# A change to a kernel

A Trainium2 kernel in Tile. Each change is traced through the code before it is run; then its result is given, and at the end why.

## The inputs

From the reference program:

~~~python
D_MODEL = 1024
BATCH = 1
SEQ = 512
DEPTH = 2
GRID_W = 64
CTX_LEN = 256
N_MIXERS = 2
N_ATTN_LAYERS = (DEPTH + N_MIXERS - 1) // N_MIXERS
N_RET_LAYERS = DEPTH // N_MIXERS
HEAD_DIM = 64
N_HEADS = D_MODEL // HEAD_DIM
N_KV_HEADS = N_HEADS // 4
GQA_GROUP = N_HEADS // N_KV_HEADS
WINDOW = 128
ATTN_BLOCK = 128
ATTN_PROJ = (N_HEADS + 2 * N_KV_HEADS) * HEAD_DIM
RET_HEADS = D_MODEL // 256
RET_QK_DIM = D_MODEL // RET_HEADS
RET_V_DIM = 2 * D_MODEL // RET_HEADS
RET_VWIDTH = 2 * D_MODEL
RET_CHUNK = 128
RET_PROJ = 2 * D_MODEL + 2 * RET_VWIDTH
D_FF = -(-8 * D_MODEL // (3 * 256)) * 256
ROPE_BASE = 10000.0
EPS = 1e-6
NEG_INF = -1e30
kernel_name = 'hybrid_swa_sink_retention_dit'
_drawn_inputs = setup_inputs
def setup_inputs(seed: int = 0) -> dict:
    key = jax.random.key(seed)
    ks = jax.random.split(key, 19)
    f32 = jnp.float32
    def nrm(k, shape, scale):
        return jax.random.normal(k, shape, f32) * scale
    gamma = 1.0 - 2.0 ** (-5.0 - np.arange(RET_HEADS))
    decay_init = jnp.asarray(np.log(gamma / (1.0 - gamma)), dtype=f32)
    return {
        'x': nrm(ks[0], (BATCH, SEQ, D_MODEL), 1.0),
        'c': nrm(ks[1], (BATCH, D_MODEL), 1.0),
        'ctx': nrm(ks[2], (BATCH, CTX_LEN, D_MODEL), 1.0),
        'c_ctx': nrm(ks[3], (D_MODEL,), 1.0),
        'ada_w': nrm(ks[4], (DEPTH, D_MODEL, 6 * D_MODEL), 0.5 * D_MODEL ** -0.5),
        'ada_b': nrm(ks[5], (DEPTH, 6 * D_MODEL), 0.02),
        'norm1_g': 1.0 + nrm(ks[6], (DEPTH, D_MODEL), 0.02),
        'norm2_g': 1.0 + nrm(ks[7], (DEPTH, D_MODEL), 0.02),
        'ffn_w_in': nrm(ks[8], (DEPTH, D_MODEL, 2 * D_FF), D_MODEL ** -0.5),
        'ffn_w_out': nrm(ks[9], (DEPTH, D_FF, D_MODEL), D_FF ** -0.5),
        'attn_w_qkv': nrm(ks[10], (N_ATTN_LAYERS, D_MODEL, ATTN_PROJ), D_MODEL ** -0.5),
        'attn_q_norm': 1.0 + nrm(ks[11], (N_ATTN_LAYERS, HEAD_DIM), 0.02),
        'attn_k_norm': 1.0 + nrm(ks[12], (N_ATTN_LAYERS, HEAD_DIM), 0.02),
        'attn_sink': nrm(ks[13], (N_ATTN_LAYERS, N_HEADS), 0.5),
        'attn_w_o': nrm(ks[14], (N_ATTN_LAYERS, N_HEADS * HEAD_DIM, D_MODEL), (N_HEADS * HEAD_DIM) ** -0.5),
        'ret_w_qkvg': nrm(ks[15], (N_RET_LAYERS, D_MODEL, RET_PROJ), D_MODEL ** -0.5),
        'ret_decay_logit': decay_init[None, None, :] + nrm(ks[16], (N_RET_LAYERS, 2, RET_HEADS), 0.01),
        'ret_gn_g': 1.0 + nrm(ks[17], (N_RET_LAYERS, RET_VWIDTH), 0.02),
        'ret_w_o': nrm(ks[18], (N_RET_LAYERS, RET_VWIDTH, D_MODEL), RET_VWIDTH ** -0.5),
    }
def setup_inputs(seed=0):
    import zlib
    import numpy as np
    out = dict(_drawn_inputs(seed))
    spreads = {}
    factors = {'norm1_g': 7.681,
     'norm2_g': 6.412,
     'attn_q_norm': 8.0,
     'attn_k_norm': 8.0,
     'attn_sink': 8.0,
     'ret_gn_g': 8.0}
    for name, (base, spread) in spreads.items():
        noise = np.random.default_rng([zlib.crc32(name.encode()), seed]).standard_normal(out[name].shape)
        drawn = base * np.exp(spread * noise) if base else spread * noise
        out[name] = jnp.asarray(drawn.astype(out[name].dtype))
    for name, factor in factors.items():
        out[name] = (out[name] * factor).astype(out[name].dtype)
    return out
~~~

## The kernel

This version passes the check below. Parts that the changes do not touch are left out, as marked.

~~~python
import math
from contextlib import ExitStack
import concourse.bass as bass
import concourse.tile as tile
from concourse import mybir
from concourse._compat import with_exitstack
F32 = mybir.dt.float32
F32R = mybir.dt.float32r
BF16 = mybir.dt.bfloat16
AF = mybir.ActivationFunctionType
ALU = mybir.AluOpType
P = 128
D = 1024
KT = D // P
SX = 512
SC = 256
HD = 64
NH = 16
NKV = 4
DFF = 2816
FT = DFF // P
FFN_GROUPS = (2, 4, 4, 4, 4, 4)
RH = 4
EPS = 1e-6
UNITS_AT = (16, 18, 20)
UNITS = (4, 5, 8)
SPLIT_AT = (2, 4)
HALVES = (slice(0, 256), slice(256, 512))
C_ADAB = 0
C_G = C_ADAB + 96
C_QG = C_G + 32
C_KG = C_QG + 1
C_SINK = C_KG + 1
C_DEC = C_SINK + 16
C_GN = C_DEC + 8
C_EPS = C_GN + 16
C_C = C_EPS + 1
N_SMALL = C_C + 16
NM = 7
PRB = 7
TTB = 6
ADA_RATE = 3.5
WO_C = "ppppvvvv"
SHIFT_AT = 3
@with_exitstack
def dit_kernel(ctx, tc, xT, cT, crow, small, consts, masks, tabs0, tabs1, jtab, adaQ, adaN, adaT, wst, out):
    nc = tc.nc
    mult, add, sub = ALU.mult, ALU.add, ALU.subtract
    PSUM = bass.MemoryType.PSUM
    NTOK = (SX, SC)
    cp = ctx.enter_context(tc.tile_pool(name="cp", bufs=1, reuse_waits="tile"))
    rp = ctx.enter_context(tc.tile_pool(name="rp", bufs=1, reuse_waits="tile"))
    psJ = ctx.enter_context(tc.tile_pool(name="psJ", bufs=1, reuse_waits="tile", space=PSUM))
    def T(pool, cols, tag, bufs, dt=F32):
        return pool.tile([P, cols], dt, tag=tag, bufs=bufs, name=tag)
    def pj(n=512):
        return T(psJ, 512, "pj", 2)[:, :n]
    sm_t = cp.tile([P, N_SMALL], F32, name="small_sb")
    cst = cp.tile([P, 256], F32, name="const_sb")
    nc.sync.dma_start(sm_t, small)
    ident, bd = cst[:, 0:128], cst[:, 128:256]
    ones = cp.tile([P, P], F32, name="ones_sb")
    nc.gpsimd.memset(ones, 1.0)
    eps = sm_t[:, C_EPS:C_EPS + 1]
    mods = {(l, s): cp.tile([P, 6, 8], F32, name=f"mod{l}{s}") for l in range(2) for s in range(2)}
    acol = {(l, s, w): cp.tile([P, 8], F32, name=f"acol{l}{s}{w}")
            for l, s, w in ((0, 0, 0), (0, 1, 0), (0, 0, 1), (0, 1, 1), (1, 0, 0), (1, 1, 0), (1, 0, 1))}
    gm2 = cp.tile([P, 32], F32, name="gm2")
    nc.vector.tensor_scalar(gm2, sm_t[:, C_G:C_G + 32], -2.0, None, op0=mult)
    qk_gain = cp.tile([P, 2], F32, name="qk_gain")
    nc.vector.tensor_scalar(qk_gain[:, 0:1], sm_t[:, C_QG:C_QG + 1], -0.25, None, op0=mult)
    nc.vector.tensor_scalar(qk_gain[:, 1:2], sm_t[:, C_KG:C_KG + 1], -2.0, None, op0=mult)
    nsink = cp.tile([P, NH], F32, name="nsink")
    nc.vector.tensor_scalar(nsink, sm_t[:, C_SINK:C_SINK + NH], -1.0, None, op0=mult)
    order = mybir.DependencyInfo(mybir.DependencyClass.NoSync, mybir.DependencyReason.DATA)
    turn = {"pre": None, "lnexp": [], "silu": []}
    def after(ins, others):
        for o in others:
            tc.add_manual_dep(ins.ins, o.ins.name, order, reason="table set turn")
    def ln_exp_turn():
        pre = nc.scalar.preload_act_table_set("natural_log_exp_and_others")
        after(pre, turn["silu"])
        turn.update(pre=pre, lnexp=[], silu=[])
    def lnexp(*args, **kw):
        ins = nc.scalar.activation(*args, **kw)
        after(ins, [turn["pre"]])
        turn["lnexp"].append(ins)
    def silu(out_, in_):
        ins = nc.scalar.activation(out_, in_, AF.Silu)
        after(ins, turn["silu"][:1] or turn["lnexp"])
        turn["silu"].append(ins)
    def fold_gain(l, s, which, d0=0, d1=8):
        g0 = (2 * l + which) * 8
        nc.vector.scalar_tensor_tensor(acol[l, s, which][:, d0:d1], mods[l, s][:, 3 * which + 1, d0:d1], 1.0,
                                       gm2[:, g0 + d0:g0 + d1], add, mult)
    wpos, wsel = [0], [0]
    def w_raw(pool=None, bufs=2):
        raw = T(pool or rp, 1024, "wraw", bufs)
        nc.sync.dma_start(raw, wst[wpos[0]])
        wpos[0] += 1
        return raw
    def w_parts(pool, own=2):
        bufs = own
        if wsel[0] % (2 + own) < 2:
            pool, bufs = rp, 2
        wsel[0] += 1
        return T(pool, 1024, "whi", bufs, F32R), T(pool, 1024, "wlo", bufs, F32R)
    def next_w(pool, own=2):
        raw = w_raw()
        hi, lo = w_parts(pool, own)
        nc.scalar.copy(hi, raw)
        nc.vector.tensor_tensor(lo, raw, hi, op=sub)
        return hi, lo
    def mm3(o, w, x, first, last):
        whi, wlo = w
        xhi, xlo = x
        nc.tensor.matmul(o, whi, xhi, start=first, stop=False)
        nc.tensor.matmul(o, wlo, xhi, start=False, stop=False)
        nc.tensor.matmul(o, whi, xlo, start=False, stop=last)
    def project(w, hs, o):
        for k in range(KT):
            mm3(o, (w[0][:, k * P:(k + 1) * P], w[1][:, k * P:(k + 1) * P]), hs[k], k == 0, k == KT - 1)
    def split(t, hi, lo):
        nc.scalar.copy(hi, t)
        return nc.vector.tensor_tensor(lo, t, hi, op=sub)
    def load_stream(s):
        res = []
        if s == 0:
            for k in range(KT):
                t = T(rp, 512, "res", 12)
                nc.sync.dma_start(t, xT[:, k, :])
                res.append(t)
        else:
            for k in range(0, KT, 2):
                t = T(rp, 512, "res", 12)
                nc.sync.dma_start(t.rearrange("p (a n) -> p a n", a=2), cT[:, k:k + 2, :])
                res += [t[:, 0:SC], t[:, SC:2 * SC]]
        return res
    def t_sq(n):
        return T(rp, 512, "sq", 2)[:, :n]
    def t_hn(n):
        return T(rp, 512, "hn", 2)[:, :n]
    def t_y(s):
        return T(rp, NTOK[s], f"y{s}", 1)
    def neg_half_rstd(y, z, tot, count):
        lnexp(y, tot, AF.Ln, scale=1.0 / count, bias=eps)
        lnexp(y, y, AF.Exp, scale=-0.5)
        nc.scalar.activation(z, y, AF.Square, scale=0.5 / math.sqrt(count))
        nc.vector.scalar_tensor_tensor(z, tot, count * EPS, z, add, mult)
        nc.vector.scalar_tensor_tensor(y, z, -0.75, y, add, mult)
    ssq = [None, None]
    def add_square(s, k, t, c=slice(None), eng=nc.vector, tmp=t_sq):
        if k == 0:
            if c.start in (None, 0):
                ssq[s] = t_y(s)
            return nc.scalar.activation(ssq[s][:, c], t[:, c], AF.Square)
        sq = tmp(NTOK[s])[:, c]
        ins = nc.scalar.activation(sq, t[:, c], AF.Square)
        eng.tensor_tensor(ssq[s][:, c], ssq[s][:, c], sq, op=add)
        return ins
    def rms(s, c=slice(None), bank=pj):
        y = ssq[s][:, c]
        n = y.shape[1]
        tot = bank()[:, :n]
        nc.tensor.matmul(tot, ones, y, start=True, stop=True)
        neg_half_rstd(y, t_sq(n), tot, D)
    def h_tiles(s):
        hi = T(rp, 512, "h", 24, F32R)
        if s == 0:
            return hi, T(rp, 512, "h", 24, F32R)
        return hi[:, 0:SC], hi[:, SC:2 * SC]
    def modulate(l, s, which, k, res, h, c=slice(None), t=None):
        y = ssq[s][:, c]
        if t is None:
            t = t_hn(y.shape[1])
        nc.vector.scalar_tensor_tensor(t, res[k][:, c], acol[l, s, which][:, k:k + 1], y, mult, mult)
        hi, lo = h[0][:, c], h[1][:, c]
        b = mods[l, s][:, 3 * which, k:k + 1]
        nc.scalar.activation(hi, t, AF.Identity, bias=b)
        return nc.vector.scalar_tensor_tensor(lo, t, b, hi, add, sub)
    def norm_mod(l, s, which, res):
        h = []
        for k in range(KT):
            h.append(h_tiles(s))
            last = modulate(l, s, which, k, res, h[k])
        return h, last
    def gated_add(s, l, part, d, o, res):
        nc.vector.scalar_tensor_tensor(res[d], o, mods[l, s][:, part, d:d + 1], res[d], mult, add)
    def cond_rows(pool):
        cr = pool.tile([P, 2048], F32, name="crow_sb")
        nc.sync.dma_start(cr, crow.broadcast_to([P, 2048]))
        for i in range(2):
            silu(cr[:, i * 1024:(i + 1) * 1024], cr[:, i * 1024:(i + 1) * 1024])
        return cr
    def ada_tile(l, part, d, streams, engines, cr, pool, bufs, behind=()):
        j = part * 8 + d
        w = T(pool, 1024, "adaw", bufs)
        nc.sync.dma_start(w, adaT[l, j])
        sums = []
        for s, e in zip(streams, engines):
            col = mods[l, s][:, part, d:d + 1]
            row = cr[:, s * 1024:(s + 1) * 1024]
            bias = sm_t[:, C_ADAB + l * 48 + j:C_ADAB + l * 48 + j + 1]
            if e == "v":
                junk = T(pool, 1024, "junk", 1, BF16)
                after(nc.vector.tensor_tensor_reduce(junk, w, row, 1.0, bias, mult, add, col), behind)
            else:
                nc.gpsimd.tensor_tensor(w, w, row, op=mult)
                def add_up(col=col, bias=bias):
                    ins = nc.scalar.activation(w, w, AF.Copy, accum_out=col)
                    nc.gpsimd.tensor_tensor(col, col, bias, op=add)
                    return ins
                sums.append(add_up)
        return sums
    A = ExitStack()
    psA = A.enter_context(tc.tile_pool(name="psA", bufs=1, reuse_waits="tile", space=PSUM))
    hp = A.enter_context(tc.tile_pool(name="hA", bufs=1, reuse_waits="tile"))
    pT = lambda: T(psA, 512, "pT", 2)
    pO = lambda: T(psA, 512, "pO", 1)
    nc.sync.dma_start(cst, consts)
    ccol = cp.tile([P, 8, 32], F32, name="ccol")
    nc.vector.memset(ccol, 0.0)
    silu(ccol[:, :, 0:2], sm_t[:, C_C:C_C + 16].rearrange("p (k s) -> p k s", s=2))
    ln_exp_turn()
    def ada_unit(u):
        part, d0 = u // 2, u % 2 * 4
        o = pj()[:, 0:P]
        for kk in range(4):
            w = T(rp, 1024, "wraw", 2)
            nc.sync.dma_start(w, adaN[u, kk])
            for a in range(2):
                for j in range(4):
# ... lines 233 to 236 left out
        nc.scalar.copy(rows, o)
        t = pj()[:, 0:P]
        nc.tensor.transpose(t, rows, ident)
        tv = t.rearrange("p (j c) -> p c j", c=32)
        for s in range(2):
            nc.vector.tensor_tensor(mods[0, s][:, part, d0:d0 + 4], tv[:, s, :],
                                    sm_t[:, C_ADAB + 4 * u:C_ADAB + 4 * u + 4], op=add)
    def ada_quarter_load(q):
        w = []
        for i in range(4):
            w.append(T(st_p, 1024, "adan", 8))
            nc.sync.dma_start(w[i], adaQ[q, i // 2, i % 2])
        return w
    def ada_quarter(q, w):
        o = pT()[:, 0:256]
        for part in range(2):
            for k2 in range(4):
                for j in range(4):
                    k = 2 * k2 + j // 2
                    c0 = (k % 4) * 256 + j % 2 * P
                    nc.tensor.matmul(o[32 * j:32 * j + 32, part * P:(part + 1) * P], ccol[:, k, :],
                                     w[2 * part + k // 4][:, c0:c0 + P], start=k2 == 0, stop=k2 == 3)
        rows = T(cp, 256, "rows", 2)
        nc.scalar.copy(rows, o)
        t = pT()[:, 0:256]
        for part in range(2):
            nc.tensor.transpose(t[:, part * P:(part + 1) * P], rows[:, part * P:(part + 1) * P], ident)
        tv = t.rearrange("p (f h d c) -> p c h f d", f=2, h=2, d=2)
        bias = sm_t[:, C_ADAB:C_ADAB + 16].rearrange("p (f d) -> p f d", f=2)[:, :, 2 * q:2 * q + 2]
        for s in range(2):
            col = mods[0, s][:, 0:2, 2 * q:2 * q + 2]
            nc.vector.tensor_tensor(col, tv[:, s, 0], bias, op=add)
            nc.vector.tensor_tensor(col, tv[:, s, 1], col, op=add)
            fold_gain(0, s, 0, 2 * q, 2 * q + 2)
    akv = A.enter_context(tc.tile_pool(name="akv", bufs=1, reuse_waits="tile"))
    psS = ExitStack()
    ps_v = psS.enter_context(tc.tile_pool(name="psS", bufs=1, reuse_waits="tile", space=PSUM))
    St = ExitStack()
    st_p = St.enter_context(tc.tile_pool(name="st", bufs=1, reuse_waits="tile"))
    h = [[], []]
    raw = []
    def load_w(pool, tag, bufs):
        raw.append(T(pool, 1024, tag, bufs))
        nc.sync.dma_start(raw[-1], wst[wpos[0]])
        wpos[0] += 1
    def split_w(pool):
        w = raw[len(wkv)]
        wkv.append((T(pool, 1024, "whi", 2, F32R), T(pool, 1024, "wlo", 2, F32R)))
        split(w, *wkv[-1])
    wkv = []
    res0 = [load_stream(0), None]
    wq = [ada_quarter_load(0)]
    load_w(rp, "wraw", 2)
    load_w(rp, "wraw", 2)
    load_w(st_p, "adan", 8)
    wq.append(ada_quarter_load(1))
    res0[1] = load_stream(1)
    load_w(st_p, "adan", 8)
    wq += [ada_quarter_load(2), ada_quarter_load(3)]
    rope0 = T(akv, 1024, "rope0", 1)
    nc.sync.dma_start(rope0.rearrange("p (a n) -> p a n", a=2), tabs0)
    mask = T(akv, NM * P, "mask", 1, BF16)
    mtmp = [t_hn(min(4, NM - i) * P) for i in range(0, NM, 4)]
    for i, mt in enumerate(mtmp):
        nc.sync.dma_start(mt, masks[:, 4 * i * P:4 * i * P + mt.shape[1]])
    kvx = [pj(), pj()]
    kvc = pO()
    kvv = [T(ps_v, 512, "kvv", 3) for _ in range(3)]
    def squares0(s):
        for k in range(KT):
            add_square(s, k, res0[s][k], tmp=(t_sq, lambda n: T(st_p, SC, "sc", 2)[:, :n])[s])
    def stats0(s):
        squares0(s)
        rms(s, bank=pT)
    def hidden0(s, *ks):
        y, ts = ssq[s], []
        for k in ks:
            h[s].append(h_tiles(s))
            ts.append(T(st_p, 512, "hs", 3)[:, :NTOK[s]])
            nc.vector.scalar_tensor_tensor(ts[-1], res0[s][k], acol[0, s, 0][:, k:k + 1], y, mult, mult)
            nc.scalar.activation(h[s][k][0], ts[-1], AF.Identity, bias=mods[0, s][:, 0, k:k + 1])
        for k, t in zip(ks, ts):
            nc.vector.scalar_tensor_tensor(h[s][k][1], t, mods[0, s][:, 0, k:k + 1], h[s][k][0], add, sub)
    def keys(s, q):
        for j in range(2):
            o = kvx[j] if s == 0 else kvc[:, j * SC:(j + 1) * SC]
            for k in (2 * q, 2 * q + 1):
                ws = slice(k * P, (k + 1) * P)
                (whi, wlo), (xhi, xlo) = wkv[j], h[s][k]
                for i, (a, b) in enumerate(((whi, xhi), (wlo, xhi), (whi, xlo))):
                    nc.tensor.matmul(o, a[:, ws], b, start=k + i == 0 and (s == 0 or j == 0),
                                     stop=k == KT - 1 and i == 2, skip_group_check=s == 1)
    def values(s, q):
        for t in ((0, 1, 2, 3), (4, 5))[s]:
            tok = slice((t - 4 * s) * P, (t - 4 * s) * P + P)
            o = kvv[t // 2][:, t % 2 * 256:t % 2 * 256 + 256]
            for k in (2 * q, 2 * q + 1):
                cs = slice((k % 4) * 256, (k % 4) * 256 + 256)
                (whi, wlo), (hi, lo) = wkv[2 + q // 2], h[s][k]
                for i, (a, b) in enumerate(((hi, whi), (hi, wlo), (lo, whi))):
                    nc.tensor.matmul(o, a[:, tok], b[:, cs], start=k + i == 0 and t % 2 == 0,
                                     stop=k == KT - 1 and i == 2, skip_group_check=True)
    with tc.manual_schedule(engines={mybir.EngineType.PE, mybir.EngineType.DVE, mybir.EngineType.Activation}):
# ... lines 340 to 350 left out
        rms(1, bank=pT)
# ... lines 352 to 374 left out
    ap = At.enter_context(tc.tile_pool(name="ap", bufs=1, reuse_waits="tile"))
# ... lines 376 to 382 left out
    def rope_key(t):
        yy = T(ap, 512, "tt", TTB)
        nc.vector.stream_shuffle(yy, t, swap16)
        nc.vector.tensor_tensor(t, t, rope0[:, 0:512], op=mult)
        nc.vector.tensor_tensor(yy, yy, rope0[:, 512:1024], op=mult)
        nc.vector.tensor_tensor(t, t, yy, op=add)
    def key_factor(i):
        tot = pT()
        nc.tensor.matmul(tot, bd, ksq[i], start=True, stop=True)
        y = T(ap, 641, "pr", PRB)[:, :512]
        neg_half_rstd(y, ksq[i], tot, HD)
        nc.vector.tensor_tensor(kn[i], kn[i], y, op=mult)
    def key_parts(e, src):
        k1, k2 = T(akv, 512, "k", 12, F32R), T(akv, 512, "k", 12, F32R)
        src = src[64 * e:64 * e + 64, :]
        nc.scalar.copy(k1[0:64, :], src)
        nc.scalar.copy(k2[64:128, :], src)
        hi_same = (k1[0:64, :], k2[64:128, :])[e]
        nc.vector.tensor_tensor(k1[64:128, :], src, hi_same, op=sub)
        nc.vector.tensor_tensor(k2[0:64, :], src, hi_same, op=sub)
        return k1, k2
    q, stats = {}, {}
    def make_q(j):
        w = next_w(ap, 1)
        qs = T(ap, 36, "qs", 4).rearrange("p (f n) -> p f n", f=3)
        sqs, o = [], [None, None]
        def part(s, k0, k1):
            if k0 == 0:
                o[s] = pj(NTOK[s])
            for k in range(k0, k1):
                mm3(o[s], (w[0][:, k * P:(k + 1) * P], w[1][:, k * P:(k + 1) * P]), h[s][k], k == 0, k == KT - 1)
# ... lines 414 to 450 left out
        def first():
            part(0, 0, 5)
        def second():
            part(0, 5, KT)
            shape(0)
            part(1, 0, 3)
        def third():
            part(1, 3, KT)
            shape(1)
# ... lines 460 to 462 left out
    with tc.manual_schedule(engines={mybir.EngineType.PE}):
# ... lines 464 to 485 left out
    psA2 = At.enter_context(tc.tile_pool(name="psA2", bufs=1, reuse_waits="tile", space=PSUM))
# ... lines 487 to 490 left out
    class Block:
        def __init__(self, g, s, b):
            self.g, self.s, self.b = g, s, b
            self.lk = list(range(max(0, b - 1), min(4, b + 2))) if s == 0 else []
            ck = [4, 5]
            self.keys = ck + self.lk if s == 0 and b == 3 else self.lk + ck
            self.pr = []
        def score(self, i):
# ... lines 499 to 533 left out
            for e in range(2):
                pt = self.pr[i - 1 + e]
                nc.gpsimd.tensor_scalar(pt[:, :n], pt[:, :n], st[:, 6 + e:7 + e], 1.0, op0=mult, op1=mult)
            if i == 3:
                self.tt = []
        def turn(self, ki):
            if ki >= len(self.keys):
                return
            tp = pT()
            for a in range(4):
                nc.tensor.transpose(tp[:, a * P:(a + 1) * P], self.pr[(0, 2, 1, 3)[a]][:, ki * P:(ki + 1) * P], ident)
            tt = T(ap, 512, "tt", TTB)
            self.last = nc.scalar.copy(tt, tp) if ki % 2 == 0 else nc.vector.tensor_copy(tt, tp)
            self.tt.append(tt)
        def output(self):
            g, s, b = self.g, self.s, self.b
            O = pO()[:, :256]
            for ki, (t, tt) in enumerate(zip(self.keys, self.tt)):
                vg = vt[t][:, g * HD:(g + 1) * HD]
                f, l = ki == 0, ki == len(self.keys) - 1
                for e in range(2):
                    ins = nc.tensor.matmul(O[64 * e:64 * e + 64, :], vg, tt[:, 256 * e:256 * e + 256], start=f, stop=l)
                    if f:
                        tc.add_manual_dep(ins.ins, self.last.ins.name, run_dep, reason="value products in one run")
# ... lines 558 to 566 left out
            if b % 2 == 0:
                o_raw[g, s, b // 2] = T(rp, 512, "res", 12)
            dst = o_raw[g, s, b // 2].rearrange("p (e b q) -> p e b q", e=2, b=2)[:, :, b % 2, :]
            nc.vector.tensor_copy(dst, O.rearrange("p (e q) -> p e q", e=2))
    def attend(g, s, b):
        blk = Block(g, s, b)
        for i in range(4):
            blk.score(i)
        for ki in range(len(blk.keys)):
            blk.turn(ki)
        blk.output()
    def split_o(g):
        for e in range(2):
            hi, lo = T(rp, 512, "h", 24, F32R), T(rp, 512, "h", 24, F32R)
            for bp in range(2):
                cs = slice(bp * 256, bp * 256 + 256)
                split(o_raw[g, 0, bp][:, e * 256:e * 256 + 256], hi[:, cs], lo[:, cs])
            o_t[0][2 * g + e] = (hi, lo)
            oc = T(rp, 512, "h", 24, F32R)
            split(o_raw[g, 1, 0][:, e * 256:e * 256 + 256], oc[:, 0:SC], oc[:, SC:])
            o_t[1][2 * g + e] = (oc[:, 0:SC], oc[:, SC:])
# ... lines 588 to 591 left out
    for e in range(2):
        kx[2 + e] = key_parts(e, kn[2])
    dec = sm_t[:, C_DEC:C_DEC + 8]
    lg = cp.tile([P, 8], F32, name="lg")
    t1 = cp.tile([P, 8], F32, name="lg_t1")
    t2 = cp.tile([P, 8], F32, name="lg_t2")
    t3 = cp.tile([P, 8], F32, name="lg_t3")
# ... lines 599 to 604 left out
    NTERM = 10
# ... lines 606 to 611 left out
    dcol = cp.tile([P, 4, RH], F32, name="dcol")
# ... lines 613 to 616 left out
    for g in range(NKV):
        for i, (s, b) in enumerate(((0, 0), (0, 1), (0, 2), (0, 3), (1, 0), (1, 1))):
            attend(g, s, b)
            if g < NKV - 1 and i in (1, 3):
                for piece in make_q(2 * g + 2 + i // 3):
                    piece()
            if 6 * g + i in UNITS_AT:
                ada_unit(UNITS[UNITS_AT.index(6 * g + i)])
            if (g, i) == SPLIT_AT:
                split_o(0)
                split_o(1)
        if g == 2:
            split_o(2)
    xr = load_stream(0)
    cres = load_stream(1)
    At.close()
    wo_p = A.enter_context(tc.tile_pool(name="wo", bufs=1, reuse_waits="tile"))
    cr = cond_rows(wo_p)
    wsel[0] = 0
    sums = []
    for d4 in range(0, KT, 4):
        w = [next_w(wo_p) for _ in range(4)]
        for s, res in ((0, xr), (1, cres)):
            for d in range(d4, d4 + 4):
                o = pj(NTOK[s])
                project(w[d - d4], o_t[s], o)
                gated_add(s, 0, 2, d, o, res)
                ins = add_square(s, d, res[d], eng=(nc.vector, nc.gpsimd)[s])
                for add_up in sums[:2]:
                    after(add_up(), [ins])
                del sums[:2]
                if s == 0:
                    for part in ((3,), (4, 3))[d // 4]:
                        sums += ada_tile(0, part, d, (0, 1), ("v", WO_C[d]), cr, wo_p, 4)
                if s == 1 and d == 4:
                    ln_exp_turn()
                    rms(0)
    assert not sums
    rms(1)
    A.close()
    def ffn(l, streams, hs, halves, extra, done, ahead=(), hm=None):
        F = ExitStack()
        psF = F.enter_context(tc.tile_pool(name="psF", bufs=1, reuse_waits="tile", space=PSUM))
        fp = F.enter_context(tc.tile_pool(name="fp", bufs=1, reuse_waits="tile"))
        count = [0]
        own = 4 if hm else 2
        sA = []
        def sums():
            q1, q2 = HALVES
            shift = mods[l, 0][:, 3]
            sh2 = T(fp, 8, "sh2", 1)
            nc.vector.tensor_tensor(sh2[:, 0:4], shift[:, 0:4], shift[:, 4:8], op=add)
            for k in range(4):
                t1, t2 = hm[k], hm[k + 4]
                nc.vector.scalar_tensor_tensor(t2[:, q2], t1[:, q2], sh2[:, k:k + 1], t2[:, q2], add, add)
                nc.vector.tensor_tensor(t1[:, q2], t1[:, q1], t1[:, q2], op=sub)
                nc.vector.scalar_tensor_tensor(t1[:, q1], t2[:, q2], shift[:, k:k + 1], t1[:, q1], sub, sub)
                nc.vector.scalar_tensor_tensor(t2[:, q1], t2[:, q1], shift[:, k + 4:k + 5], t1[:, q1], add, sub)
                for t in (t2, t1):
                    sA.append((T(fp, 512, "sA", 16, F32R), T(fp, 512, "sA", 16, F32R)))
                    split(t, *sA[-1])
        def operand_a(n):
            if isinstance(n, int):
                return lambda k: [a[:, HALVES[n % 2 if n < 3 else n == 3]] for a in sA[2 * k + (n in (2, 3))]]
            c, k0 = HALVES[n[0] == "2"], 4 * (n[1] == "2")
            return lambda k: [a[:, c] for a in hs[0][k0 + k]]
        def hidden_seven(act):
            g, u = w_raw(fp, 2), w_raw()
            b = {"11": w_parts(fp, own)}
            b["22"] = T(rp, 512, "h", 24, F32R), T(rp, 512, "h", 24, F32R)
            b["14"], b["32"] = w_parts(fp, own), w_parts(fp, own)
            l_, r_ = slice(0, 512), slice(512, 1024)
            split(g, *b["11"])
            nc.vector.tensor_tensor(g[:, l_], u[:, l_], g[:, l_], op=sub)
            split(u[:, r_], *b["22"])
            nc.vector.tensor_tensor(u[:, l_], u[:, r_], u[:, l_], op=sub)
            nc.vector.tensor_tensor(u[:, r_], u[:, r_], g[:, l_], op=sub)
            nc.vector.tensor_tensor(g[:, r_], g[:, r_], u[:, r_], op=sub)
            split(u, *b["32"])
            split(g, *b["14"])
            def product(o, a, n, c0, first):
                x = operand_a(a)
                for k in range(4):
                    ws = slice(c0 + k * P, c0 + (k + 1) * P)
                    (whi, wlo), (xhi, xlo) = (a[:, ws] for a in b[n]), x(k)
                    for i, (p, r) in enumerate(((whi, xhi), (wlo, xhi), (whi, xlo))):
                        nc.tensor.matmul(o, p, r, start=first and k + i == 0, stop=k == 3 and i == 2,
                                         skip_group_check=not first)
            X, Y, Z = (T(psF, 512, n, 2)[:, 0:SC] for n in "XYZ")
            t, up = t_hn(SX), t_sq(SX)
            e1, e2 = T(rp, 512, "res", 12), T(rp, 512, "res", 12)
            p1, z1, u2, u3 = e1[:, HALVES[0]], e1[:, HALVES[1]], e2[:, HALVES[0]], e2[:, HALVES[1]]
            product(Y, "11", "11", 0, True)
            nc.scalar.copy(p1, Y)
            product(Z, 1, "14", 0, True)
            nc.scalar.copy(z1, Z)
            product(Y, 2, "32", 512, False)
            nc.scalar.copy(u2, Y)
            product(X, "12", "11", 512, True)
            nc.vector.tensor_tensor(t[:, HALVES[0]], p1, X, op=add)
            silu(t[:, HALVES[0]], t[:, HALVES[0]])
            product(Y, 3, "32", 0, False)
            nc.scalar.copy(u3, Y)
            product(Z, 4, "22", 0, False)
            nc.vector.tensor_tensor(up[:, HALVES[0]], u2, Z, op=add)
            product(Y, "22", "14", 512, False)
            nc.vector.tensor_tensor(up[:, HALVES[1]], u3, z1, op=add)
            silu(t[:, HALVES[1]], Y)
            nc.vector.tensor_tensor(t, t, up, op=mult)
            hi, lo = T(fp, 512, "ax", 11, F32R), T(fp, 512, "ax", 11, F32R)
            split(t, hi, lo)
            act[0].append((hi, lo))
            count[0] += 1
        def hidden(act, first):
            if hm and count[0] >= 2:
                return hidden_seven(act)
            if hm and count[0] == 1:
                sums()
            w = ahead.pop(0) if ahead else [next_w(fp, own), next_w(fp, own)]
            if count[0] == SHIFT_AT:
                wsel[0] += 2
            for s, _ in streams:
                n = NTOK[s]
                if s == 0:
                    gu = None if hm else T(psF, 1024, "gu", 2)
                    hi, lo = T(fp, 512, "ax", 11, F32R), T(fp, 512, "ax", 11, F32R)
                else:
                    gu = T(psF, 512, "guc", 2)
                    hl = T(fp, 512, "ac", 6, F32R)
                    hi, lo = hl[:, 0:SC], hl[:, SC:]
                go, uo = (gu[:, 0:n], gu[:, n:2 * n]) if gu else (T(psF, 512, "X", 2), T(psF, 512, "Y", 2))
                for c in HALVES if count[0] < halves else (slice(0, n),):
                    hc = [(a[:, c], b[:, c]) for a, b in hs[s]]
                    project(w[0], hc, go[:, c])
                    project(w[1], hc, uo[:, c])
                t = (t_hn, t_sq)[s](n)
                silu(t, go)
                nc.vector.tensor_tensor(t, t, uo, op=mult)
                last = split(t, hi, lo)
                act[s].append((hi, lo))
            extra(count[0], first, fp, [last])
            count[0] += 1
        def output(act, gsz, final):
            nd = 1024 // (gsz * P)
            w = []
            def one(s, res, d):
                while len(w) * nd <= d:
                    w.append(next_w(fp, own))
                wd = w[d // nd]
                o = pj(NTOK[s])
                for k in range(gsz):
                    c0 = k * nd * P + (d % nd) * P
                    mm3(o, (wd[0][:, c0:c0 + P], wd[1][:, c0:c0 + P]), act[s][k], k == 0, k == gsz - 1)
                gated_add(s, l, 5, d, o, res)
                if final:
                    done(s, d, res[d])
            if final:
                for s, res in streams:
                    for d in range(KT):
                        one(s, res, d)
            else:
                for d in range(KT):
                    for s, res in streams:
                        one(s, res, d)
        prev = None
        for gsz in FFN_GROUPS:
            act = {s: [] for s, _ in streams}
            for f in range(gsz):
                hidden(act, f == 0)
                if f == 0 and prev is not None:
                    output(*prev, False)
            prev = (act, gsz)
        output(*prev, True)
        F.close()
    gate2 = [(0, 5, d, (0, 1)) for d in range(KT)]
    ada_q = [(1, part, d, (0, 1)) for part in (0, 1) for d in range(KT)]
    ada_q += [(1, part, d, (0,)) for part in (2, 3, 4, 5) for d in range(KT)]
    cr_f, ada_n = [None], [0]
    def ada_step(i, first, pool, behind):
        if i == 0:
            cr_f[0] = cond_rows(pool)
        for _ in range((2, 4, 2)[i] if i < 3 else 0):
            ada_tile(*gate2.pop(0), ("v", "v"), cr_f[0], pool, 2, behind)
        while not first and ada_q and ada_n[0] < ADA_RATE * (i - 2):
            l, part, d, ss = ada_q.pop(0)
            ada_n[0] += len(ss)
            ada_tile(l, part, d, ss, ("v",) * len(ss), cr_f[0], pool, 2, behind)
    def square_and_stats(s, d, t):
        add_square(s, d, t, eng=(nc.vector, nc.gpsimd)[s])
        if s == 1 and d == 1:
            ln_exp_turn()
            rms(0)
        if s == 1 and d == KT - 1:
            rms(1)
    for s in range(2):
        fold_gain(0, s, 1)
    hx, _ = norm_mod(0, 0, 1, xr)
    hc, _ = norm_mod(0, 1, 1, cres)
    ffn(0, ((0, xr), (1, cres)), (hx, hc), 0, ada_step, square_and_stats)
    for l, s, w in ((1, 0, 0), (1, 1, 0), (1, 0, 1)):
        fold_gain(l, s, w)
    wsel[0] = 0
    wq = [next_w(None), next_w(None)]
    R = ExitStack()
    psR = R.enter_context(tc.tile_pool(name="psR", bufs=1, reuse_waits="tile", space=PSUM))
    qp = R.enter_context(tc.tile_pool(name="qp", bufs=1, reuse_waits="tile"))
    pv = lambda: T(psR, 512, "pv", 2)
    h = [norm_mod(1, 0, 0, xr)[0], norm_mod(1, 1, 0, cres)[0]]
    rope1 = T(qp, 1024, "rope1", 1)
    nc.sync.dma_start(rope1.rearrange("p (a n) -> p a n", a=2), tabs1)
    cos1, sin1 = rope1[:, 0:512], rope1[:, 512:1024]
    jt = T(qp, 1152, "jt", 1)
    nc.sync.dma_start(jt, jtab)
    def rope_pair(o, tag):
        res = []
        for op, f0, f1 in ((sub, cos1, sin1), (add, sin1, cos1)):
            a, b = t_hn(SX), t_sq(SX)
            nc.vector.tensor_tensor(a, o[0], f0, op=mult)
            nc.vector.tensor_tensor(b, o[1], f1, op=mult)
            nc.gpsimd.tensor_tensor(a, a, b, op=op)
            hi, lo = T(qp, 512, tag, 4, F32R), T(qp, 512, tag, 4, F32R)
            split(a, hi, lo)
            res.append((hi, lo))
        return res
    def strips(hd):
        lf, lb = lg[:, hd:hd + 1], lg[:, 4 + hd:5 + hd]
        nlb = dcol[:, 3, hd:hd + 1]
        dx, dcx, dt_ = T(qp, 896, "dx", 1), T(qp, 640, "dcx", 1), T(qp, 640, "dt", 1)
        lnexp(dx[:, 512:896], jt[:, 128:512], AF.Exp, scale=lf)
        lnexp(dx[:, 0:384], jt[:, 0:384], AF.Exp, scale=nlb, bias=dcol[:, 2, hd:hd + 1])
        lnexp(dt_[:, 0:128], jt[:, 640:768], AF.Exp, scale=lf)
        lnexp(dt_[:, 128:256], jt[:, 768:896], AF.Exp, scale=lb)
        nc.vector.tensor_tensor(dt_[:, 0:256], dt_[:, 0:256], jt[:, 896:1152], op=mult)
        nc.vector.tensor_tensor(dx[:, 384:512], dt_[:, 0:128], dt_[:, 128:256], op=add)
        lnexp(dcx, jt[:, 0:640], AF.Exp, scale=lf, bias=dcol[:, 0, hd:hd + 1])
        lnexp(dt_, jt[:, 0:640], AF.Exp, scale=nlb, bias=dcol[:, 1, hd:hd + 1])
        nc.vector.tensor_tensor(dcx, dcx, dt_, op=add)
        return dx, dcx
    dx, dcx = strips(0)
    for hd in range(RH):
        o = []
        for i in range(2):
            w = wq[i] if hd == 0 else next_w(qp)
            oo = pj()
            project(w, h[0], oo)
            o.append(oo)
        qh = rope_pair(o, "rq")
        wk = [next_w(qp), next_w(qp)]
        o = []
        for i in range(2):
            oo = pv()
            project(wk[i], h[0], oo)
            o.append(oo)
        kh = rope_pair(o, "rk")
        kch = []
        for i in range(2):
            oo = pj()[:, :SC]
            project(wk[i], h[1], oo)
            kk = T(qp, 512, "rkc", 2, F32R)
            split(oo, kk[:, 0:SC], kk[:, SC:])
            kch.append((kk[:, 0:SC], kk[:, SC:]))
        wv = [next_w(qp) for _ in range(4)]
        acc = [T(psR, 1024, "acc", 2), T(psR, 1024, "acc", 2)]
        ov = [acc[n // 2][:, (n % 2) * 512:(n % 2) * 512 + 512] for n in range(4)]
        def scores(m):
            s = 0 if m < 4 else 1
            mm = m - 4 * s
            tok = slice(mm * P, mm * P + P)
            vo = pv()
            for k in range(KT):
                wk_ = wv[k // 2]
# ... lines 888 to 891 left out
                nc.tensor.matmul(vo, lo[:, tok], wk_[0][:, cs], start=False, stop=k == KT - 1)
            vhi, vlo = T(rp, 512, "res", 12, F32R), T(rp, 512, "res", 12, F32R)
            split(vo, vhi, vlo)
            so = pj()
            kk = kh if s == 0 else kch
            for i in range(2):
                khi, klo = kk[i]
# ... lines 899 to 901 left out
                nc.tensor.matmul(so, klo[:, tok], qhi, start=False, stop=i == 1)
            sd = T(qp, 512, "sd", 1)
            dec_ap = dx[:, 384 - 128 * mm:896 - 128 * mm] if s == 0 else dcx[:, 128 - 128 * mm:640 - 128 * mm]
            nc.vector.scalar_tensor_tensor(sd, so, 1.0 / 16.0, dec_ap, mult, mult)
            shi, slo = T(qp, 512, "ss", 4, F32R), T(qp, 512, "ss", 4, F32R)
            split(sd, shi, slo)
            return (vhi, vlo), (shi, slo)
        def accumulate(m, v, sc):
            for n in range(4):
                ns = slice(n * P, n * P + P)
                nc.tensor.matmul(ov[n], sc[0][:, ns], v[0], start=m == 0, stop=False)
                nc.tensor.matmul(ov[n], sc[0][:, ns], v[1], start=False, stop=False)
                nc.tensor.matmul(ov[n], sc[1][:, ns], v[0], start=False, stop=m == 5)
        pend = None
        for m in range(6):
            cur = scores(m)
            if pend is not None:
                accumulate(m - 1, *pend)
            pend = cur
        accumulate(5, *pend)
        if hd:
            ln_exp_turn()
        yn = []
        mv = T(qp, 24, "mv", 1)
        mean, var = mv[:, 0:8:2], mv[:, 1:8:2]
        r, z = mv[:, 8:12], mv[:, 12:16]
        for n in range(4):
            bst = T(qp, 8, "bst", 4)
            nc.vector.bn_stats(bst[:, 0:6], ov[n])
            nc.vector.bn_aggr(mv[:, 2 * n:2 * n + 2], bst[:, 0:6])
        lnexp(r, var, AF.Ln, bias=eps)
        lnexp(r, r, AF.Exp, scale=-0.5)
        nc.vector.tensor_tensor(z, r, r, op=mult)
# ... lines 935 to 937 left out
        for n in range(4):
            yt_ = T(qp, 512, "yn", 4)
            nc.vector.tensor_scalar(yt_, ov[n], mv[:, 2 * n:2 * n + 1], r[:, n:n + 1], op0=sub, op1=mult)
            yn.append(yt_)
        if hd < RH - 1:
            dx, dcx = strips(hd + 1)
        yt = []
        for e in range(4):
            w = next_w(qp)
            go = pj()
            project(w, h[0], go)
            sg = T(qp, 512, "sg", 2)
            silu(sg, go)
            tp = pv()
            for n in range(4):
                nc.tensor.transpose(tp[:, n * P:(n + 1) * P], yn[n][:, e * P:(e + 1) * P], ident)
            j = C_GN + hd * 4 + e
            nc.vector.scalar_tensor_tensor(sg, tp, sm_t[:, j:j + 1], sg, mult, mult)
            hi, lo = T(qp, 512, "yt", 8, F32R), T(qp, 512, "yt", 8, F32R)
            split(sg, hi, lo)
            yt.append((hi, lo))
        w = []
        def out_tile(d, c):
            while len(w) * 2 <= d:
                w.append(next_w(qp))
            oo = pv()[:, c]
            for k in range(4):
                c0 = k * 256 + (d % 2) * P
                mm3(oo, (w[d // 2][0][:, c0:c0 + P], w[d // 2][1][:, c0:c0 + P]),
                    (yt[k][0][:, c], yt[k][1][:, c]), k == 0, k == 3)
            nc.vector.scalar_tensor_tensor(xr[d][:, c], oo, mods[1, 0][:, 2, d:d + 1], xr[d][:, c], mult, add)
# ... lines 969 to 972 left out
        hx = [h_tiles(0) for _ in range(KT)]
        hm = [T(rp, 512, "h", 24) for _ in range(KT)]
# ... lines 975 to 983 left out
        ahead = [[next_w(None), next_w(None)]]
# ... lines 985 to 989 left out
def _cols(w, n0, n):
    return w[:, n0:n0 + n].reshape(KT, P, n).transpose(1, 0, 2).reshape(P, KT * n)
def _weight_stream(np, qkv, wo0, ffn_in, ffn_out, qkvg, wo1):
# ... lines 993 to 997 left out
    def q_tile(j):
        ch.append(_cols(qkv, 128 * j, 128))
# ... lines 1000 to 1004 left out
    for d in range(KT):
        ch.append(_cols(wo0, 128 * d, 128))
    def ffn(w_in, w_out):
        def output(f0, gsz):
            nd = 1024 // (gsz * P)
            rows = w_out[f0 * P:(f0 + gsz) * P].reshape(gsz, P, D).transpose(1, 0, 2)
            for i in range(D // (nd * P)):
                ch.append(rows[:, :, i * nd * P:(i + 1) * nd * P].reshape(P, 1024))
        f0, prev = 0, None
        for gsz in FFN_GROUPS:
            for f in range(f0, f0 + gsz):
                ch.append(_cols(w_in, 128 * f, 128))
                ch.append(_cols(w_in, DFF + 128 * f, 128))
                if f == f0 and prev is not None:
                    output(*prev)
            prev = (f0, gsz)
            f0 += gsz
        output(*prev)
    ffn(ffn_in[0], ffn_out[0])
    perm = np.concatenate([np.arange(0, 64), np.arange(128, 192), np.arange(64, 128), np.arange(192, 256)])
    for hd in range(RH):
# ... lines 1026 to 1037 left out
def _angles(np, head_dim):
    ax = head_dim // 2
    inv = (np.float32(10000.0) ** (-np.arange(0, ax, 2, dtype=np.float32) / np.float32(ax))).astype(np.float32)
    pos = np.arange(SX)
    ar = ((pos // 64).astype(np.float32)[:, None] * inv).astype(np.float64)
    ac = ((pos % 64).astype(np.float32)[:, None] * inv).astype(np.float64)
    f = np.float32
    return np.cos(ar).astype(f), np.sin(ar).astype(f), np.cos(ac).astype(f), np.sin(ac).astype(f)
# ... lines 1046 to 1058 left out
    cr, sr, cc, sc = _angles(np, 64)
# ... lines 1060 to 1062 left out
    cr, sr, cc, sc = _angles(np, 256)
# ... lines 1064 to 1096 left out
def kernel(**inputs):
# ... lines 1098 to 1103 left out
    for name, a in arrs.items():
        arrays[f"in_{name}_dram"] = a
        args.append(nc.dram_tensor(f"in_{name}_dram", a.shape, mybir.dt.from_np(a.dtype),
                                   kind="ExternalInput").ap())
    args.append(nc.dram_tensor("out_0_dram", (P, KT, SX), F32, kind="ExternalOutput").ap())
# ... lines 1109 to 1114 left out
~~~

## The check

Each version is built for the chip and then run in the instruction-level simulator with its race detector on. The run must end, and the outputs must be finite and agree with the reference within bounds. A version can fail by a data race, a semaphore race, a deadlock, NaN or inf, wrong values, a read of memory that it has not written, or a refusal by the build. The simulator fills memory that was never written with NaN and refuses most reads of bytes that still belong to an earlier tile. Tile gives a tile its slot at its first write; tiles of one tag take their slots in the order in which the code first writes them, while other ready work may be reordered; a deadlock over slots is found when the kernel is built. The race detector takes semaphore waits and drains, with what follows from them, as order. Queue order serves between TensorE's matmuls and transposes, except in the row-tile case below; on another engine it does not order a compute instruction's write after an earlier compute instruction's read, whatever the distance. It also counts as data races, when nothing orders them, two engines on one PSUM bank and 32-partition quadrant, reads included; two matmuls from different row tiles of one tiling mode into one bank and quadrant; and two Pool instructions in which different Q7 cores both read or both write the same 16 partitions, the cores being counted from each operand's start partition. A wait on an engine's compute instruction covers its earlier compute instructions. Most reads of SBUF or PSUM bytes last written under another tensor's name are refused, padding included.

## Change 1, to the kernel above

~~~diff
--- before.py
+++ after.py
@@ -22,8 +22,8 @@
 FFN_GROUPS = (2, 4, 4, 4, 4, 4)
 RH = 4
 EPS = 1e-6
-UNITS_AT = (16, 18, 20)
-UNITS = (4, 5, 8)
+UNITS_AT = (14, 16, 18, 20)
+UNITS = (4, 5, 8, 6)
 SPLIT_AT = (2, 4)
 HALVES = (slice(0, 256), slice(256, 512))
 C_ADAB = 0
@@ -40,7 +40,6 @@
 PRB = 7
 TTB = 6
 ADA_RATE = 3.5
-WO_C = "ppppvvvv"
 SHIFT_AT = 3
 @with_exitstack
 def dit_kernel(ctx, tc, xT, cT, crow, small, consts, masks, tabs0, tabs1, jtab, adaQ, adaN, adaT, wst, out):
@@ -120,6 +119,12 @@
     def project(w, hs, o):
         for k in range(KT):
             mm3(o, (w[0][:, k * P:(k + 1) * P], w[1][:, k * P:(k + 1) * P]), hs[k], k == 0, k == KT - 1)
+    def project_pair(ws, hs, os, between=None):
+        for k in range(KT):
+            for w, o in zip(ws, os):
+                mm3(o, (w[0][:, k * P:(k + 1) * P], w[1][:, k * P:(k + 1) * P]), hs[k], k == 0, k == KT - 1)
+            if k == 2 and between:
+                between()
     def split(t, hi, lo):
         nc.scalar.copy(hi, t)
         return nc.vector.tensor_tensor(lo, t, hi, op=sub)
@@ -192,26 +197,15 @@
         for i in range(2):
             silu(cr[:, i * 1024:(i + 1) * 1024], cr[:, i * 1024:(i + 1) * 1024])
         return cr
-    def ada_tile(l, part, d, streams, engines, cr, pool, bufs, behind=()):
+    def ada_tile(l, part, d, streams, cr, pool, bufs, behind=()):
         j = part * 8 + d
         w = T(pool, 1024, "adaw", bufs)
         nc.sync.dma_start(w, adaT[l, j])
-        sums = []
-        for s, e in zip(streams, engines):
-            col = mods[l, s][:, part, d:d + 1]
-            row = cr[:, s * 1024:(s + 1) * 1024]
-            bias = sm_t[:, C_ADAB + l * 48 + j:C_ADAB + l * 48 + j + 1]
-            if e == "v":
-                junk = T(pool, 1024, "junk", 1, BF16)
-                after(nc.vector.tensor_tensor_reduce(junk, w, row, 1.0, bias, mult, add, col), behind)
-            else:
-                nc.gpsimd.tensor_tensor(w, w, row, op=mult)
-                def add_up(col=col, bias=bias):
-                    ins = nc.scalar.activation(w, w, AF.Copy, accum_out=col)
-                    nc.gpsimd.tensor_tensor(col, col, bias, op=add)
-                    return ins
-                sums.append(add_up)
-        return sums
+        for s in streams:
+            junk = T(pool, 1024, "junk", 1, BF16)
+            after(nc.vector.tensor_tensor_reduce(junk, w, cr[:, s * 1024:(s + 1) * 1024], 1.0,
+                                                 sm_t[:, C_ADAB + l * 48 + j:C_ADAB + l * 48 + j + 1], mult, add,
+                                                 mods[l, s][:, part, d:d + 1]), behind)
     A = ExitStack()
     psA = A.enter_context(tc.tile_pool(name="psA", bufs=1, reuse_waits="tile", space=PSUM))
     hp = A.enter_context(tc.tile_pool(name="hA", bufs=1, reuse_waits="tile"))
@@ -633,7 +627,7 @@
     wo_p = A.enter_context(tc.tile_pool(name="wo", bufs=1, reuse_waits="tile"))
     cr = cond_rows(wo_p)
     wsel[0] = 0
-    sums = []
+    ada_wo = [(part, d) for part in (3, 4) for d in range(4, KT)]
     for d4 in range(0, KT, 4):
         w = [next_w(wo_p) for _ in range(4)]
         for s, res in ((0, xr), (1, cres)):
@@ -641,20 +635,15 @@
                 o = pj(NTOK[s])
                 project(w[d - d4], o_t[s], o)
                 gated_add(s, 0, 2, d, o, res)
-                ins = add_square(s, d, res[d], eng=(nc.vector, nc.gpsimd)[s])
-                for add_up in sums[:2]:
-                    after(add_up(), [ins])
-                del sums[:2]
-                if s == 0:
-                    for part in ((3,), (4, 3))[d // 4]:
-                        sums += ada_tile(0, part, d, (0, 1), ("v", WO_C[d]), cr, wo_p, 4)
+                add_square(s, d, res[d])
+                if ada_wo and (s or d < 4):
+                    ada_tile(0, *ada_wo.pop(0), (0, 1), cr, wo_p, 4)
                 if s == 1 and d == 4:
                     ln_exp_turn()
                     rms(0)
-    assert not sums
-    rms(1)
+    assert not ada_wo
     A.close()
-    def ffn(l, streams, hs, halves, extra, done, ahead=(), hm=None):
+    def ffn(l, streams, hs, halves, extra, done, ahead=(), hm=None, between=None):
         F = ExitStack()
         psF = F.enter_context(tc.tile_pool(name="psF", bufs=1, reuse_waits="tile", space=PSUM))
         fp = F.enter_context(tc.tile_pool(name="fp", bufs=1, reuse_waits="tile"))
@@ -728,11 +717,11 @@
             act[0].append((hi, lo))
             count[0] += 1
         def hidden(act, first):
-            if hm and count[0] >= 2:
+            if hm and count[0] >= 3:
                 return hidden_seven(act)
-            if hm and count[0] == 1:
+            w = ahead.pop(0) if ahead else [next_w(fp, own), next_w(fp, own)]
+            if hm and count[0] == 2:
                 sums()
-            w = ahead.pop(0) if ahead else [next_w(fp, own), next_w(fp, own)]
             if count[0] == SHIFT_AT:
                 wsel[0] += 2
             for s, _ in streams:
@@ -747,8 +736,11 @@
                 go, uo = (gu[:, 0:n], gu[:, n:2 * n]) if gu else (T(psF, 512, "X", 2), T(psF, 512, "Y", 2))
                 for c in HALVES if count[0] < halves else (slice(0, n),):
                     hc = [(a[:, c], b[:, c]) for a, b in hs[s]]
-                    project(w[0], hc, go[:, c])
-                    project(w[1], hc, uo[:, c])
+                    if count[0] < max(halves, 1) and s == 0:
+                        project_pair(w, hc, (go[:, c], uo[:, c]), between if count[0] == 0 else None)
+                    else:
+                        project(w[0], hc, go[:, c])
+                        project(w[1], hc, uo[:, c])
                 t = (t_hn, t_sq)[s](n)
                 silu(t, go)
                 nc.vector.tensor_tensor(t, t, uo, op=mult)
@@ -796,23 +788,24 @@
         if i == 0:
             cr_f[0] = cond_rows(pool)
         for _ in range((2, 4, 2)[i] if i < 3 else 0):
-            ada_tile(*gate2.pop(0), ("v", "v"), cr_f[0], pool, 2, behind)
+            ada_tile(*gate2.pop(0), cr_f[0], pool, 2, behind)
         while not first and ada_q and ada_n[0] < ADA_RATE * (i - 2):
             l, part, d, ss = ada_q.pop(0)
             ada_n[0] += len(ss)
-            ada_tile(l, part, d, ss, ("v",) * len(ss), cr_f[0], pool, 2, behind)
+            ada_tile(l, part, d, ss, cr_f[0], pool, 2, behind)
     def square_and_stats(s, d, t):
         add_square(s, d, t, eng=(nc.vector, nc.gpsimd)[s])
         if s == 1 and d == 1:
             ln_exp_turn()
             rms(0)
-        if s == 1 and d == KT - 1:
-            rms(1)
     for s in range(2):
         fold_gain(0, s, 1)
     hx, _ = norm_mod(0, 0, 1, xr)
-    hc, _ = norm_mod(0, 1, 1, cres)
-    ffn(0, ((0, xr), (1, cres)), (hx, hc), 0, ada_step, square_and_stats)
+    hc = []
+    def context_norm(l, which, to, bank=pj):
+        rms(1, bank=bank)
+        to += norm_mod(l, 1, which, cres)[0]
+    ffn(0, ((0, xr), (1, cres)), (hx, hc), 0, ada_step, square_and_stats, between=lambda: context_norm(0, 1, hc))
     for l, s, w in ((1, 0, 0), (1, 1, 0), (1, 0, 1)):
         fold_gain(l, s, w)
     wsel[0] = 0
@@ -821,7 +814,7 @@
     psR = R.enter_context(tc.tile_pool(name="psR", bufs=1, reuse_waits="tile", space=PSUM))
     qp = R.enter_context(tc.tile_pool(name="qp", bufs=1, reuse_waits="tile"))
     pv = lambda: T(psR, 512, "pv", 2)
-    h = [norm_mod(1, 0, 0, xr)[0], norm_mod(1, 1, 0, cres)[0]]
+    h = [norm_mod(1, 0, 0, xr)[0], []]
     rope1 = T(qp, 1024, "rope1", 1)
     nc.sync.dma_start(rope1.rearrange("p (a n) -> p a n", a=2), tabs1)
     cos1, sin1 = rope1[:, 0:512], rope1[:, 512:1024]
@@ -855,11 +848,15 @@
     dx, dcx = strips(0)
     for hd in range(RH):
         o = []
-        for i in range(2):
-            w = wq[i] if hd == 0 else next_w(qp)
-            oo = pj()
-            project(w, h[0], oo)
-            o.append(oo)
+        if hd == 0:
+            o = [pj(), pj()]
+            project_pair(wq, h[0], o, lambda: context_norm(1, 0, h[1], pv))
+        else:
+            for i in range(2):
+                w = next_w(qp)
+                oo = pj()
+                project(w, h[0], oo)
+                o.append(oo)
         qh = rope_pair(o, "rq")
         wk = [next_w(qp), next_w(qp)]
         o = []
~~~

### Trace

1. Hunks, in order.
 - `UNITS_AT`/`UNITS`: a fourth unit, 6, at index 20; unit 4 now runs at index 14. Touches `adaN[6]`, "wraw", `pj`, `mods[0, s]`.
 - `WO_C` removed.
 - `project_pair` added: two matmul chains interleaved per k, with a callback after k == 2.
 - `ada_tile` loses its `engines` argument and the Pool branch.
 - wo loop: list `ada_wo`, all `add_square` on `nc.vector`, trailing `rms(1)` removed.
 - `ffn`: new `between`; seven-product path from count 3; `sums()` at count 2, after the weights.
 - Hidden tiles of stream 0 with `count[0] < max(halves, 1)` use `project_pair`.
 - `ada_step` calls take the new signature.
 - `square_and_stats` loses `rms(1)`; `context_norm` added; `hc` and `h[1]` start as empty lists.
 - Retention head 0 uses `project_pair` with the callback on `pv`.

2. Modulation coverage. Does every column of `mods[0, s]` still get written? `ada_unit` has `part, d0 = u // 2, u % 2 * 4`. Units 4 and 5 give part 2, d 0..7; unit 8 gives part 4, d 0..3; unit 6 gives part 3, d 0..3. `ada_wo` lists (3,4)..(3,7), (4,4)..(4,7): eight tiles. Parts 0 and 1 come from the quarters, part 5 from `gate2`. Coverage is complete. Unit 6's bias starts at `C_ADAB + 4 * u` = +24 = part 3, d 0: right.

3. Does the list empty before `assert not ada_wo`? The test is `s or d < 4`. In d4 = 0: s = 0 pops at d 0..3 (4 pops), s = 1 pops at d 0..3 (4 pops). Total 8; the second d4 pops nothing. The assert holds, and all tiles precede `fold_gain(0, s, 1)`, which reads part 4.

4. Unit 4 now runs at 14 = 6·2 + 2, so g = 2, i = 2; unit 6 runs at 20 = 6·3 + 2, so g = 3, i = 2. No `make_q` falls there (i must be 1 or 3) and `SPLIT_AT` is index 16. Four "wraw" loads in a ring of two are read by matmuls traced before the next. `wpos` does not move, so the weight stream stays aligned. Two `pj` slots serve `o` and `t`. `adaN` is laid out in lines left out; the index 6 lies below 8, which is already used.

5. `ada_tile` calls. wo: `ada_tile(0, *ada_wo.pop(0), (0, 1), cr, wo_p, 4)` binds l, part, d, streams, cr, pool, bufs. `ada_step`: `*gate2.pop(0)` supplies (0, 5, d, (0, 1)), then `cr_f[0], pool, 2, behind`. Both match. The remaining `tensor_tensor_reduce` has the form of the old "v" branch, with SBUF operands on VectorE. The removed Pool branch wrote `w` in place and was finished by `add_up`; nothing else read those products.

6. `add_square(s, d, res[d])` for s = 1 now adds on VectorE: `ssq[1]` and `sq` are SBUF tiles, and Tile draws the waits from the tile accesses. `ssq[1]` is complete when the loop ends. Who turns it into the factor? Only `context_norm`, through `rms(1, bank=bank)`. The tag "y1" has one slot, and its next holder comes in the final FFN output, after `context_norm(0, ...)` has read it. `A.close()` now comes earlier, but `rms` touches `rp`, `psJ` and `cp` only.

7. Is the callback run before the context stream needs `hs[1]`? In `ffn(0, ..., 0, ...)`, count 0 and halves 0: `max(halves, 1)` = 1, so s = 0 takes `project_pair`, with one trip of c, and `between` runs once at k == 2. `to += norm_mod(...)[0]` extends the same list object that was passed as `hs[1]`. The loop then reaches s = 1 and builds its comprehension over 8 pairs. Inside `hidden`, `hc` is a local name, so the lambda still sees the outer list. Later counts take the plain branch. Closed.

8. PSUM in `ffn(0)`: "gu" 2 × 2 banks, "guc" 2, "pj" 2: 8 banks. The pair writes `gu[:, 0:512]` and `gu[:, 512:1024]`, two separate banks. The Trainium skill's PSUM page says that a `first_mm` clears bits over its own 2 KiB bank; here each open group has its own bank, so neither chain clears the other. The statistics matmul inside the run goes to a `pj` bank, a third one.

9. Halves in `ffn` 1: the call is left out. If count 0 runs two halves, each pass of the pair completes `go[:, c]` and `uo[:, c]` before the second half's start; go and uo are separate "X" and "Y" tiles. The second start clears bits, not finished data. `between` defaults to None there.

10. Slots of "h" (24). `hx` takes 16 at `norm_mod(0, 0, 1, xr)`; the context takes 8 (one tile per k) in the callback. The 24 earlier holders, `o_t`, are last read by wo projections traced earlier. No h tile waits on a later instruction. In retention the same count holds: 16 for `h[0]`, then 8.

11. Retention head 0: `o = [pj(), pj()]` are both open when the callback runs. Would a third `pj` deadlock? The callback passes `pv`, a ring of 2 in `psR` (pv 2, acc 4, pj 2 = 8 banks). `tot` is read by `neg_half_rstd` and freed before the key projections take `pv`. `h[1]` is filled before the `kch` projection reads it. `wq` needs no pool: `wsel` is 0 and 1, both below 2, so `rp` is chosen. `cres` keeps its "res" slots a little longer; the `vhi`/`vlo` tiles that reuse them are traced after.

12. Activation table turns. In wo, `ln_exp_turn()` at s = 1, d = 4 resets the lists. The deferred `rms(1)` calls `lnexp`, which appends to `turn["lnexp"]` before the first `silu(t, go)` of the FFN; that silu is placed after the whole list. `cond_rows` in `ada_step` comes later still. In retention, the turn starts at s = 1, d = 1 of the last output; `strips(0)` and the callback both precede the first `silu(sg, go)`. No cycle arises.

13. `ffn` 1 at count 2. `hidden` now takes `next_w` twice: two chunks of `wst`, as `hidden_seven` took through `w_raw` twice. Does the chunk layout suit the plain path? `hidden_seven` treats `g` as eight 128-column blocks in k order, halves at 512, with "12" times the second half of "11" added to "11" times the first; that is what `project` uses. The layer 1 stream lines are left out, but both paths read the same form.

14. `sums()` at count 2 writes `sA` before count 3, the first `hidden_seven`. `hm` frees 8 "h" slots there; "22" takes two of them from count 3 on. `w_parts` with own = 4 walks 6 slots, 2 in `rp` and 4 in `fp`; three consecutive pairs are distinct at any phase, so the moved phase cannot block. `SHIFT_AT` 3 is not reached in the plain path with `hm`, as before. "X" and "Y" still get one pair at count 2 from rings of 2; "ax" counts are unchanged.

15. Forecast: no step led to a fault. The riskiest new access is the context hidden read for s = 1, whose producer moved into the middle of a product run; it closes with `to += norm_mod(l, 1, which, cres)[0]`, run at k == 2 of stream 0, and with `pv` where both `pj` slots are held. What remains open is the left-out layout of `adaN[6]`. The version is expected to pass.

Verdict before the run: it passes the check (chance of passing: 87 in 100).

### Result

The version passed the check.

## Why change 1 passed

A near version deadlocked:

~~~text
DeadlockException: Deadlock detected!
Tile pj_9126 (needed by I-9127, InstMatmult from kernel.py::170) is waiting for a slot of tag 'pj' (without tag= or offset=, a tile's tag is its name) of pool 'psJ' (bufs=2); all of that tag's slots are held by pj_9106, pj_9107.
Tile dx_9735 (needed by I-9738, InstActivation from kernel.py::84) is waiting for a slot of tag 'dx' (without tag= or offset=, a tile's tag is its name) of pool 'qp' (bufs=1); all of that tag's slots are held by dx_9094.
[cut]
~~~

From that version to this one:

~~~diff
--- before.py
+++ after.py
@@ -803,6 +803,6 @@
     hx, _ = norm_mod(0, 0, 1, xr)
     hc = []
-    def context_norm(l, which, to):
-        rms(1)
+    def context_norm(l, which, to, bank=pj):
+        rms(1, bank=bank)
         to += norm_mod(l, 1, which, cres)[0]
     ffn(0, ((0, xr), (1, cres)), (hx, hc), 0, ada_step, square_and_stats, between=lambda: context_norm(0, 1, hc))
@@ -851,5 +851,5 @@
         if hd == 0:
             o = [pj(), pj()]
-            project_pair(wq, h[0], o, lambda: context_norm(1, 0, h[1]))
+            project_pair(wq, h[0], o, lambda: context_norm(1, 0, h[1], pv))
         else:
             for i in range(2):
~~~

The riskiest place is retention head 0. `o = [pj(), pj()]` fills both slots of tag "pj" in `psJ` (bufs=2). `project_pair` opens both chains at k == 0, then calls the callback after k == 2, before either chain has its remaining products. `rms` inside that callback needs a bank of its own for `tot`.

In the near version `context_norm` called `rms(1)`, so `tot` came from the default `bank=pj`, a third tile of that tag. The message shows it: `pj_9126`, needed by an `InstMatmult`, waits while `pj_9106` and `pj_9107` hold all slots, very likely the two `o` tiles. Those are released only after `rope_pair` reads them, which follows the rest of the chains. Code order alone would not hold those products back, since other ready work may be reordered; but `rope_pair` writes what it reads from them into tiles of tags "hn" and "sq", whose first writes follow, in code order, those of `rms` and `modulate` in the callback. Those wait for `tot`, so neither side could move. The `dx` wait in the message is likely a consequence further on.

Here `context_norm(1, 0, h[1], pv)` passes `bank=pv` into `rms(1, bank=bank)`. `pv` is a separate tag in `psR` with two slots, not yet used by head 0's key projections. In the first FFN the default `pj` stays safe, because its paired outputs are "gu" tiles. The deciding rule, that a tile waits for a slot of its own tag, comes from the message.

On a chip. No chip run of this version is shown, and a pass in the simulator leaves that open.

The trace in hindsight. Step 11 decided it: it asked whether a third `pj` would deadlock and closed on `pv`. Step 7 closes the callback's order and step 8 the first FFN's banks (2 × 2 + 2 + 2 = 8).

Step 13 holds: `hidden_seven` also takes two chunks, and it splits `g` whole into "11" before any `sub`, then uses both halves as `project` does; only whether the layer 1 stream is written in that form rested on left-out lines. The pass settles that for the values, along with the `adaN[6]` layout left open in steps 4 and 15. Step 9 also rested on the left-out second `ffn` call.

To carry over. When work is moved into the middle of open accumulation chains, count the slots of each tag it takes against those the open outputs already hold; a tile of a full tag deadlocks if the work that frees its holders itself waits on that tile, through data or through the slot order of another tag.
